# A change to a kernel

A Trainium2 kernel in Tile. Each change is traced through the code before it is run; then its result is given, and at the end why.

## The inputs

From the reference program:

~~~python
D_MODEL = 1024
BATCH = 1
SEQ = 2048
DEPTH = 1
CTX_LEN = 256
GRID_W = 64
CHUNK = 128
ROWS_PER_CHUNK = CHUNK // GRID_W
GM_HEADS = 8
GM_HEAD_DIM = 128
GM_WIDTH = GM_HEADS * GM_HEAD_DIM
SSD_HEADS = 16
SSD_HEAD_DIM = 64
SSD_WIDTH = SSD_HEADS * SSD_HEAD_DIM
SSD_STATE = 128
SSD_GROUPS = 2
SSD_HPG = SSD_HEADS // SSD_GROUPS
SSD_CONV = 5
SSD_CHUNK = 128
CONV_CH = SSD_WIDTH + 2 * SSD_GROUPS * SSD_STATE
SSD_IN_WIDTH = SSD_WIDTH + CONV_CH + 2 * SSD_HEADS
MIX_WIDTH = GM_WIDTH + SSD_WIDTH
IN_WIDTH = 2 * GM_WIDTH + SSD_IN_WIDTH
FFN_HIDDEN = -(-8 * D_MODEL // (3 * 256)) * 256
N_MOD = 6
EPS = 1e-6
kernel_name = "hybrid_gmlp_ssd_dit_block"
_first_inputs = setup_inputs
_narrow_inputs = setup_inputs
~~~

The reference program's inputs, by name, type and shape:

~~~text
x: float32 [1, 2048, 1024]
c: float32 [1, 1024]
ctx: float32 [1, 256, 1024]
c_ctx: float32 [1024]
w_ada: float32 [1, 1024, 6144]
b_ada: float32 [1, 6144]
norm1_w: float32 [1, 1024]
w_in: float32 [1, 1024, 4640]
gm_norm_w: float32 [1, 1024]
gm_ws: float32 [1, 8, 128, 128]
gm_bs: float32 [1, 8, 128]
conv_w: float32 [1, 5, 1536]
conv_b: float32 [1, 1536]
ssd_A_log: float32 [1, 2, 16]
ssd_dt_bias: float32 [1, 2, 16]
ssd_D: float32 [1, 16]
ssd_norm_w: float32 [1, 1024]
w_out: float32 [1, 2048, 1024]
norm2_w: float32 [1, 1024]
ffn_w13: float32 [1, 1024, 5632]
ffn_w2: float32 [1, 2816, 1024]
final_norm_w: float32 [1024]
~~~

## The kernel

This version passes the check below. Parts that the changes do not touch are left out, as marked.

~~~python
from contextlib import ExitStack
import concourse.bass as bass
import concourse.tile as tile
from concourse import bass_utils, mybir
from concourse._compat import with_exitstack
F32 = mybir.dt.float32
F32R = mybir.dt.float32r
I32 = mybir.dt.int32
AF = mybir.ActivationFunctionType
ALU = mybir.AluOpType
PSUM = bass.MemoryType.PSUM
P = 128
D = 1024
KT = D // P
SEQ = 2048
CTX = 256
NCH = SEQ // P
NCC = CTX // P
TB = 512
BLK = 1024
NH = 16
HD = 64
STR_P = (1, 2, 6, 5, 7, 3, 4)
AQ = {p: i for i, p in enumerate(STR_P)}
WQ = {6: 0, 5: 1, 7: 2, 3: 3}
NT2 = 18
NW4 = 5
NHL = 9
NTMA = 14
NREC = 2
NX = 8
PRE = 3
NWP = 6
SIDE = 2.74
ADA0 = 4
NSK = 2
MOD1 = (1, 0, 1, 1, 0, 1, 1, 1)
XBC_ORDER = (8, 10, 9, 11, 0, 1, 2, 3, 4, 5, 6, 7)
HID = 2816
NJ = HID // P
EPS = 1e-6
GELU_C = 0.7978845608028654
GELU_A = 0.044715
U_XBC = 0
U_U = U_XBC + 12
U_V = U_U + 8
U_Z = U_V + 8
U_O = U_Z + 8
U_F = U_O + 16
N_UNITS = U_F + 3 * NJ
V_BADA = 0
V_N1 = 48
V_N2 = 56
V_FN = 64
V_SN = 72
V_GN = 80
V_CB = 88
V_CW = 100
V_N = V_CW + 60
C_LE = 0
C_GT = 128
C_GE = 256
C_LT = 384
C_ID = 512
C_N = 640
R_X = 0
R_B = 512
R_C = 640
R_WF = 768
R_WB = 896
R_N = 1024
@with_exitstack
def kernel_body(ctx: ExitStack, tc: tile.TileContext, xT, ctxp, cc, crow, wad1, wad2, vecs, rows,
                             gmb, wall, wdt, gmw, csts, outT, dbg=None):
    nc = tc.nc
    V, S, G, PE, DMA = nc.vector, nc.scalar, nc.gpsimd, nc.tensor, nc.sync
    keep = ctx.enter_context(tc.tile_pool(name="keep", bufs=1))
    pjs = ctx.enter_context(ExitStack())
    wp = pjs.enter_context(tc.tile_pool(name="wp", bufs=NWP))
    ws = pjs.enter_context(tc.tile_pool(name="ws", bufs=2))
    ap_ = pjs.enter_context(tc.tile_pool(name="act", bufs=16))
    xi = pjs.enter_context(tc.tile_pool(name="xin", bufs=NX))
    sp = pjs.enter_context(tc.tile_pool(name="sml", bufs=8))
    psm = ctx.enter_context(tc.tile_pool(name="psm", bufs=4, space=PSUM))
    pss = ctx.enter_context(tc.tile_pool(name="pss", bufs=4, space=PSUM))
    mix = ctx.enter_context(ExitStack())
    cst = mix.enter_context(tc.tile_pool(name="cst", bufs=1))
    tpa = mix.enter_context(tc.tile_pool(name="tmpa", bufs=NTMA))
    def tma():
        return tpa.tile([P, 520], F32, name="tma", tag="tma")
    tmp = tma
    def xin():
        return xi.tile([P, 520], F32, name="xin", tag="xin")
    def sml():
        return sp.tile([P, 64], F32, name="sml", tag="sml")
    def mmp():
        return psm.tile([P, TB], F32, name="mmp", tag="mmp")
    def smp():
        return pss.tile([P, TB], F32, name="smp", tag="smp")
    def actt():
        return ap_.tile([P, 2, TB], F32R, name="actt", tag="actt")
    def bc(ap, n):
        return ap.broadcast_to(list(ap.shape[:-1]) + [n])
    rec = [[tc.dram_tile([4 if i < 4 else 2, P, R_N], F32, name=f"rec{i}{g}") for g in range(2)] for i in range(5)]
    fscr = [tc.dram_tile([1, 4 * 32 * P], F32, name=f"fscr{i}") for i in range(4)]
    hscr = [tc.dram_tile([P, D], F32, name=f"hscr{i}") for i in range(NCH)]
# ... lines 107 to 115 left out
    cc_sb = keep.tile([P, KT, 2], F32, name="cc_sb")
    DMA.dma_start(cc_sb, cc)
    vec = keep.tile([P, V_N], F32, name="vec")
    ident = keep.tile([P, P], F32, name="ident")
    ones = keep.tile([P, P], F32, name="ones")
    V.memset(ones, 1.0)
    eps_t = keep.tile([P, 1], F32, name="eps_t")
    V.memset(eps_t, EPS)
    m_sb = keep.tile([P, 48, 2], F32, name="m_sb")
    a1 = keep.tile([P, KT, 2], F32, name="a1")
    a2 = keep.tile([P, KT], F32, name="a2")
    sc_t = keep.tile([P, KT, 2], F32, name="sc_t")
    S.activation(sc_t, cc_sb, AF.Tanh, scale=0.5)
    V.scalar_tensor_tensor(out=sc_t, in0=sc_t, scalar=1.0, in1=cc_sb, op0=ALU.add, op1=ALU.mult)
    def ada_load(n):
        for _ in range(n):
            w = actt().bitcast(F32).rearrange("p a b -> p (a b)")
            DMA.dma_start(w, wad1[len(ada_w)])
            ada_w.append(w)
    def ada_mm(nb, rs):
        pr = mmp()
        for k in range(KT):
            PE.matmul(pr[0:2, :], lhsT=sc_t[:, k, :], rhs=ada_w[nb * 4 + k // 2][:, (k % 2) * TB:(k % 2 + 1) * TB], start=(k == 0), stop=(k == KT - 1))
        r = tmp()
        V.tensor_scalar(out=r[0:2, :TB], in0=pr[0:2, :], scalar1=0.5, scalar2=None, op0=ALU.mult)
        rs.append(r)
    def ada_fin(rs):
        pt = smp()
        for i in range(16):
            PE.transpose(out=pt[:, 2 * i:2 * i + 2], in_=rs[i // 4][0:2, (i % 4) * P:(i % 4 + 1) * P], identity=ident[0:2, 0:2])
        V.tensor_tensor(out=m_sb[:, 0:16, :], in0=pt[:, :32].rearrange("p (a b) -> p a b", b=2),
                        in1=bc(vec[:, V_BADA:V_BADA + 16].rearrange("p (a o) -> p a o", o=1), 2), op=ALU.add)
    def ada_rest(mk):
        sb = []
        for i in range(2):
            r, t = mk()[:, :TB], mk()[:, :TB]
            DMA.dma_start(r, crow[:, i * TB:(i + 1) * TB].broadcast_to([P, TB]))
            S.activation(t, r, AF.Tanh, scale=0.5)
            V.scalar_tensor_tensor(out=r, in0=t, scalar=1.0, in1=r, op0=ALU.add, op1=ALU.mult)
            sb.append(r)
        mr = keep.tile([P, 32, 2], F32, name="mr")
        for i in range(32):
# ... lines 158 to 163 left out
        V.tensor_tensor(out=m_sb[:, 16:48, 0], in0=mr[:, :, 0], in1=mr[:, :, 1], op=ALU.add)
        V.tensor_tensor(out=m_sb[:, 16:48, 0], in0=m_sb[:, 16:48, 0], in1=vec[:, V_BADA + 16:V_BADA + 48], op=ALU.add)
        V.scalar_tensor_tensor(out=a2, in0=m_sb[:, 32:40, 0], scalar=1.0, in1=vec[:, V_N2:V_N2 + 8], op0=ALU.add, op1=ALU.mult)
# ... lines 167 to 173 left out
    def unit(u):
        assert order[upos[1]] == u
        upos[1] += 1
        while upos[0] < min(len(order), upos[1] + PRE):
            fifo.append(load_unit(order[upos[0]]))
            upos[0] += 1
        return fifo.pop(0)
    def load_unit(u):
        st = ws.tile([P, D], F32, name="ws", tag="ws")
        DMA.dma_start(st, wall[u])
        hi = wp.tile([P, D], F32R, name="whi", tag="whi")
        lo = wp.tile([P, D], F32R, name="wlo", tag="wlo")
        S.copy(hi, st)
        V.tensor_tensor(out=lo, in0=st, in1=hi.bitcast(F32), op=ALU.subtract)
        return hi, lo
    def mm3(ps, terms, late=False):
        n = len(terms)
        if late:
            for i, (lh, ll, rh, rl) in enumerate(terms):
                PE.matmul(ps, lhsT=lh, rhs=rh, start=(i == 0), stop=False)
                PE.matmul(ps, lhsT=ll, rhs=rh, start=False, stop=False)
            for i, (lh, ll, rh, rl) in enumerate(terms):
                PE.matmul(ps, lhsT=lh, rhs=rl, start=False, stop=(i == n - 1))
            return
        for i, (lh, ll, rh, rl) in enumerate(terms):
            PE.matmul(ps, lhsT=lh, rhs=rh, start=(i == 0), stop=False)
            PE.matmul(ps, lhsT=lh, rhs=rl, start=False, stop=False)
            PE.matmul(ps, lhsT=ll, rhs=rh, start=False, stop=(i == n - 1))
    def newton(ms, w):
        y = sml()[:, :w]
        yi = y.bitcast(I32)
        a = sml()[:, :w]
        V.tensor_scalar(out=yi, in0=ms.bitcast(I32), scalar1=1, scalar2=None, op0=ALU.arith_shift_right)
        V.tensor_scalar(out=yi, in0=yi, scalar1=-1, scalar2=0x5F3759DF, op0=ALU.mult, op1=ALU.add)
        for _ in range(3):
            V.tensor_tensor(out=a, in0=y, in1=y, op=ALU.mult)
            V.scalar_tensor_tensor(out=a, in0=a, scalar=-0.5, in1=ms, op0=ALU.mult, op1=ALU.mult)
            V.scalar_tensor_tensor(out=y, in0=a, scalar=1.5, in1=y, op0=ALU.add, op1=ALU.mult)
        return y
    def rstd_of(ps, n, mk):
        rb, t = mk(), mk()
        S.activation(rb[:, :n], ps[:, :n], AF.Ln, scale=1.0 / D, bias=eps_t)
        S.activation(rb[:, :n], rb[:, :n], AF.Exp, scale=-0.5)
        V.scalar_tensor_tensor(out=t[:, :n], in0=rb[:, :n], scalar=-0.5 / D, in1=rb[:, :n], op0=ALU.mult, op1=ALU.mult)
        V.scalar_tensor_tensor(out=t[:, :n], in0=ps[:, :n], scalar=EPS * D, in1=t[:, :n], op0=ALU.add, op1=ALU.mult)
        V.scalar_tensor_tensor(out=rb[:, :n], in0=t[:, :n], scalar=1.5, in1=rb[:, :n], op0=ALU.add, op1=ALU.mult)
        return rb
    def sq_acc(acc, x, mk, eng=V):
        sq = mk()
        S.activation(sq[:, :TB], x, AF.Square)
        if acc is None:
            return sq
        eng.tensor_tensor(out=acc[:, :TB], in0=acc[:, :TB], in1=sq[:, :TB], op=ALU.add)
        return acc
    def rstd_store(acc, dst, mk):
        ps = smp()
        PE.matmul(ps, lhsT=ones, rhs=acc[:, :TB], start=True, stop=True)
        rb = rstd_of(ps, TB, mk)
        DMA.dma_start(dst, rb[0:1, :TB])
    def stats_x(tb, mk):
        acc = None
        for k in range(KT):
            t = mk()
            DMA.dma_start(t[:, :TB], xT[k * P:(k + 1) * P, tb * TB:(tb + 1) * TB])
            acc = sq_acc(acc, t[:, :TB], mk)
            yield
        yield
        rstd_store(acc, rscr[tb], mk)
        yield
    def load_rb(src, mk):
        rb = mk()
        DMA.dma_start(rb[:, :TB], src.broadcast_to([P, TB]))
        return rb
    def modulate(xt, rb, dst, eng, a, sh):
        xt, rb = xt[:, :TB], rb[:, :TB]
        hi, lo = dst[:, 0, :], dst[:, 1, :]
        if eng is V:
            V.scalar_tensor_tensor(out=xt, in0=xt, scalar=a, in1=rb, op0=ALU.mult, op1=ALU.mult)
            S.activation(hi, xt, AF.Identity, bias=sh)
            V.scalar_tensor_tensor(out=lo, in0=xt, scalar=sh, in1=hi.bitcast(F32), op0=ALU.add, op1=ALU.subtract)
        else:
            G.tensor_tensor(out=xt, in0=xt, in1=rb, op=ALU.mult)
            S.activation(hi, xt, AF.Identity, scale=a, bias=sh)
            G.tensor_scalar(out=xt, in0=xt, scalar1=a, scalar2=sh, op0=ALU.mult, op1=ALU.add)
            V.tensor_tensor(out=lo, in0=xt, in1=hi.bitcast(F32), op=ALU.subtract)
    def load_h1(tb, rb):
        hs = []
        for k in range(KT):
            t = xin()
            DMA.dma_start(t[:, :TB], xT[k * P:(k + 1) * P, tb * TB:(tb + 1) * TB])
            h = actt()
            modulate(t, rb, h, (G, V)[MOD1[k]], a1[:, k, 0:1], m_sb[:, k, 0:1])
            hs.append(h)
        return hs
    def sum_sq(xs, n, eng=V):
        acc = None
        for x in xs:
            sq = tma()
            S.activation(sq[:, :n], x, AF.Square)
            if acc is not None:
                eng.tensor_tensor(out=acc[:, :n], in0=acc[:, :n], in1=sq[:, :n], op=ALU.add)
            else:
                acc = sq
        ps = smp()
        PE.matmul(ps[:, :n], lhsT=ones, rhs=acc[:, :n], start=True, stop=True)
        return rstd_of(ps, n, tma)
    NX2 = CTX + 2
    ada_w, ada_r = [], []
    ada_load(ADA0)
    x2s = []
    for k in range(KT):
        t = xin()
        DMA.dma_start(t[:, :TB], xT[k * P:(k + 1) * P, 2 * TB:3 * TB])
        x2s.append(t[:, :TB])
    ada_load(16 - ADA0)
    DMA.dma_start(vec, vecs)
    DMA.dma_start(ident, csts[:, C_ID:C_ID + P])
    xcs = []
    for i in range(KT // 2):
        t = wp.tile([P, D], F32R, name="wlo", tag="wlo").bitcast(F32)
        DMA.dma_start(t[:, :2 * NX2], ctxp[i])
        xcs.append(t[:, :2 * NX2])
    x3t = [wp.tile([P, D], F32R, name="whi", tag="whi").bitcast(F32) for _ in range(4)]
    x3s = [x3t[k // 2][:, (k % 2) * TB:(k % 2 + 1) * TB] for k in range(KT)]
    def first_units():
        fifo.append(load_unit(order[upos[0]]))
        upos[0] += 1
    def load_x3():
        for k in range(KT):
            DMA.dma_start(x3s[k], xT[k * P:(k + 1) * P, 3 * TB:4 * TB])
    def scale(xs, rb, n, eng):
        for x in xs:
            eng.tensor_tensor(out=x, in0=x, in1=rb[:, :n], op=ALU.mult)
    ada_mm(0, ada_r)
    rb2 = sum_sq(x2s, TB)
    scale(x2s, rb2, TB, V)
    ada_mm(1, ada_r)
    ada_mm(2, ada_r)
    first_units()
    load_x3()
    first_units()
    rbc = sum_sq([t[:, i * NX2:(i + 1) * NX2] for t in xcs for i in range(2)], NX2)
    ada_mm(3, ada_r)
    ada_fin(ada_r)
    V.scalar_tensor_tensor(
        out=a1, in0=m_sb[:, 8:16, :], scalar=1.0,
        in1=bc(vec[:, V_N1:V_N1 + 8].rearrange("p (a o) -> p a o", o=1), 2), op0=ALU.add, op1=ALU.mult)
    cw = cst.tile([P, 12, 6], F32, name="cw")
    V.tensor_scalar(out=cw[:, :, 0:5], in0=vec[:, V_CW:V_CW + 60].rearrange("p (a b) -> p a b", b=5),
                    scalar1=0.5, scalar2=None, op0=ALU.mult)
    V.tensor_scalar(out=cw[:, :, 5], in0=vec[:, V_CB:V_CB + 12], scalar1=0.5, scalar2=None, op0=ALU.mult)
    masks = cst.tile([P, C_ID], F32, name="masks")
    DMA.dma_start(masks, csts[:, 0:C_ID])
    row = cst.tile([P, 80], F32, name="row")
    DMA.dma_start(row, rows.broadcast_to([P, 80]))
    wd2 = cst.tile([P, KT + 1, 2, 32], F32R, name="wd2")
    wd2f = wd2.rearrange("p a b c -> p (a b c)")
    wd = tma()[:, :(KT + 1) * 32]
    G.memset(wd[:, KT * 32:], 0.0)
    DMA.dma_start(wd[:, :KT * 32], wdt)
    wd = wd.rearrange("p (a c) -> p a c", c=32)
    S.copy(wd2[:, :, 0, :], wd)
    V.tensor_tensor(out=wd2[:, :, 1, :], in0=wd, in1=wd2[:, :, 0, :].bitcast(F32), op=ALU.subtract)
    sel = cst.tile([64, 32], F32, name="sel")
    V.tensor_tensor(out=sel, in0=ident[0:64, 0:32], in1=ident[0:64, 32:64], op=ALU.add)
    negA = cst.tile([P, 32], F32, name="negA")
    S.activation(negA, row[:, 32:64], AF.Exp)
    V.tensor_scalar(out=negA, in0=negA, scalar1=-1.0, scalar2=None, op0=ALU.mult)
    NT = NCH + NCC
    dt_sb = cst.tile([P, NT, 32], F32, name="dt_sb")
    acs = cst.tile([P, NT, 32], F32, name="acs")
    nacs = cst.tile([P, NT, 16], F32, name="nacs")
    eac = cst.tile([P, NT, 32], F32, name="eac")
    ddt = cst.tile([P, NT, 32], F32, name="ddt")
    tot = cst.tile([P, NT, 32], F32, name="tot")
    halo = cst.tile([P, 12, 2], F32, name="halo")
    def dt_block(c0, stat):
        nch = sum(n for n, _ in stat) // P
        dfs = []
        for n, xs in stat:
            pd = mmp()
            for k in range(KT):
                for h in range(2):
                    PE.matmul(pd[:, :n], lhsT=wd2f[:, k * 64:k * 64 + P], rhs=xs[k][h], start=(k == 0 and h == 0), stop=(k == KT - 1 and h == 1))
            df = tmp()
            S.copy(df[0:64, :n], pd[0:64, :n])
            dfs.append((df, n))
        yield
        ps = smp()
        i = 0
        for df, n in dfs:
            for c in range(n // P):
                PE.matmul(ps[:, i * 32:(i + 1) * 32], lhsT=df[0:64, c * P:(c + 1) * P], rhs=sel, start=True, stop=True)
                i += 1
        w = nch * 32
        r = tma()
        e = tma()
        v3 = lambda t: t[:, :w].rearrange("p (a b) -> p a b", b=32)
        V.tensor_tensor(out=v3(r), in0=v3(ps), in1=row[:, 0:32].rearrange("p (o b) -> p o b", o=1).broadcast_to([P, nch, 32]), op=ALU.add)
        S.activation(e[:, :w], r[:, :w], AF.Abs)
        S.activation(e[:, :w], e[:, :w], AF.Exp, scale=-1.0)
        S.activation(e[:, :w], e[:, :w], AF.Ln, bias=1.0)
        dt = dt_sb[:, c0:c0 + nch, :]
        V.scalar_tensor_tensor(out=dt, in0=v3(r), scalar=0.0, in1=v3(e), op0=ALU.max, op1=ALU.add)
        a = r
        V.tensor_tensor(out=v3(a), in0=dt, in1=negA.rearrange("p (o b) -> p o b", o=1).broadcast_to([P, nch, 32]), op=ALU.mult)
        f, b = slice(0, 16), slice(16, 32)
        pi, px, pt = smp(), smp(), smp()
        for pp, mf, mb in ((pi, C_LE, C_GE), (px, C_GT, C_LT)):
            PE.matmul(v3(pp)[:, :, f], lhsT=masks[:, mf:mf + P], rhs=v3(a)[:, :, f], start=True, stop=True)
            PE.matmul(v3(pp)[:, :, b], lhsT=masks[:, mb:mb + P], rhs=v3(a)[:, :, b], start=True, stop=True)
        PE.matmul(pt[:, :w], lhsT=ones, rhs=a[:, :w], start=True, stop=True)
        cs = slice(c0, c0 + nch)
        V.tensor_copy(acs[:, cs, :], v3(pi))
        V.tensor_scalar(out=nacs[:, cs, :], in0=acs[:, cs, 16:32], scalar1=-1.0, scalar2=None, op0=ALU.mult)
        for q in range(2):
            pq = smp()
            c4 = c0 + q * 4
            PE.transpose(out=pq[:, :P], in_=acs[:, c4:c4 + 4, :].rearrange("p a b -> p (a b)"), identity=ident)
            t = tma()
            S.copy(t[:, :P], pq[:, :P])
            DMA.dma_start(fscr[c4 // 4].rearrange("o (r x) -> (o r) x", x=P), t[:, :P])
        S.activation(eac[:, cs, :], v3(pi), AF.Exp)
        S.activation(ddt[:, cs, :], v3(px), AF.Exp)
        V.tensor_tensor(out=ddt[:, cs, :], in0=ddt[:, cs, :], in1=dt, op=ALU.mult)
        S.activation(tot[:, cs, :], v3(pt), AF.Exp)
    def conv(raw, ch, n):
        acc = tma()
        S.activation(acc[:, :n], raw[:, 0:n], AF.Identity, scale=cw[:, ch, 0:1], bias=cw[:, ch, 5:6])
        for j in range(1, 5):
            V.scalar_tensor_tensor(out=acc[:, :n], in0=raw[:, j:j + n], scalar=cw[:, ch, j:j + 1], in1=acc[:, :n],
                                   op0=ALU.mult, op1=ALU.add)
        th = tma()
        S.activation(th[:, :n], acc[:, :n], AF.Tanh)
        V.scalar_tensor_tensor(out=acc[:, :n], in0=th[:, :n], scalar=1.0, in1=acc[:, :n], op0=ALU.add, op1=ALU.mult)
        return acc
    def to_tok(o, n, q, ch):
        g, coff = (ch // 4, R_X + (ch % 4) * P) if ch < 8 else (ch - 8, R_B)
        nt = n // P
        ps = smp()
        for c in range(nt):
            PE.transpose(out=ps[:, c * P:(c + 1) * P], in_=o[:, c * P:(c + 1) * P], identity=ident)
        t = tma()
        S.copy(t[:, :n], ps[:, :n])
        DMA.dma_start(rec[q][g][:, :, coff:coff + P].rearrange("c p x -> p c x"),
                      t[:, :n].rearrange("p (c x) -> p c x", x=P))
    def xbc(blk, hs, hc, tail):
        tb0 = blk * 2
        bt = {}
        def convs(ch, raws, rc):
            return (conv(rc, ch, 256) if rc is not None else None), [conv(raws[j], ch, TB) for j in range(2)]
        def finish(ch, oc, os):
            if oc is not None:
                to_tok(oc, 256, 4, ch)
                yield
            for j in range(2):
                o = os[j]
                q = tb0 + j
                if ch < 10:
                    to_tok(o, TB, q, ch)
                if ch in (8, 9):
                    bt[j] = o
                if ch >= 10:
                    g = ch - 10
                    DMA.dma_start(rec[q][g][:, :, R_C:R_C + P].rearrange("c p x -> p c x"),
                                  o[:, :TB].rearrange("p (c x) -> p c x", x=P))
                    ps = smp()
                    for c in range(4):
                        cs = slice(c * P, (c + 1) * P)
                        PE.matmul(ps[:, cs], lhsT=bt[j][:, cs], rhs=o[:, cs], start=True, stop=True)
                    for roff, m in ((R_WF, C_LE), (R_WB, C_GE)):
                        t = tma()
                        V.tensor_tensor(out=t[:, :TB].rearrange("p (c x) -> p c x", x=P), in0=ps.rearrange("p (c x) -> p c x", x=P),
                                        in1=masks[:, m:m + P].rearrange("p (o x) -> p o x", o=1).broadcast_to([P, 4, P]), op=ALU.mult)
                        DMA.dma_start(rec[q][g][:, :, roff:roff + P].rearrange("c p x -> p c x"),
                                      t[:, :TB].rearrange("p (c x) -> p c x", x=P))
                yield
        def mm_ctx(ch, u, raws, rc):
            hi, lo = u
            psc = mmp()
            cs = slice(256, 258) if ch >= 10 else slice(0, 258)
            mm3(psc[:, cs], [(hi[:, k * P:(k + 1) * P], lo[:, k * P:(k + 1) * P], hc[k][:, 0, cs], hc[k][:, 1, cs]) for k in range(KT)])
            S.copy(raws[0][:, 0:2], psc[:, 256:258])
            if ch < 10:
                S.copy(rc[:, 2:258], psc[:, 0:256])
                G.memset(rc[:, 0:2], 0.0)
                G.memset(rc[:, 258:260], 0.0)
        def mm_x(ch, u, raws, j, late=False):
            hi, lo = u
            ps = mmp()
            mm3(ps, [(hi[:, k * P:(k + 1) * P], lo[:, k * P:(k + 1) * P], hs[j][k][:, 0, :], hs[j][k][:, 1, :]) for k in range(KT)], late)
            S.copy(raws[j][:, 2:514], ps)
            if j == 0:
                G.tensor_copy(raws[1][:, 0:2], raws[0][:, 512:514])
                if blk == 1:
                    G.tensor_copy(halo[:, ch, :], raws[0][:, 2:4])
            else:
                G.tensor_copy(raws[0][:, 514:516], raws[1][:, 2:4])
                if blk == 1:
                    G.memset(raws[1][:, 514:516], 0.0)
                else:
                    G.tensor_copy(raws[1][:, 514:516], halo[:, ch, :])
        def bufs(ch):
            return [xin() for _ in range(2)], (tmp() if hc is not None and ch < 10 else None)
        pre = {}
        if hc is not None:
            for ch in XBC_ORDER[:NSK]:
                pre[ch] = (unit(U_XBC + ch),) + bufs(ch)
# ... lines 482 to 485 left out
        for ch in XBC_ORDER:
            if s1 is not None:
                s3, s2 = s2, (s1[0],) + convs(*s1)
            if ch in pre:
# ... lines 490 to 492 left out
            else:
                u = unit(U_XBC + ch)
                raws, rc = bufs(ch)
                if hc is not None:
                    mm_ctx(ch, u, raws, rc)
                else:
                    G.memset(raws[0][:, 0:2], 0.0)
                for j in range(2):
                    mm_x(ch, u, raws, j)
                    yield
                    if j == 0 and s3 is not None:
                        yield from finish(*s3)
                        s3 = None
            if s3 is not None:
                yield from finish(*s3)
                s3 = None
# ... lines 509 to 514 left out
    def gelu2(ps, mk):
        s = mk()
        S.activation(s[:, :TB], ps, AF.Square, scale=GELU_A ** 0.5)
        V.scalar_tensor_tensor(out=s[:, :TB], in0=s[:, :TB], scalar=1.0, in1=ps, op0=ALU.add, op1=ALU.mult)
        S.activation(s[:, :TB], s[:, :TB], AF.Tanh, scale=GELU_C)
        V.scalar_tensor_tensor(out=s[:, :TB], in0=s[:, :TB], scalar=1.0, in1=ps, op0=ALU.add, op1=ALU.mult)
        return s
    def stat_terms(hs, c, us, off):
        j, cc_ = divmod(c, 4)
        cs = slice(cc_ * P, (cc_ + 1) * P)
        r = []
        for k in range(KT):
            hi, lo = us[k // 2]
            fs = slice((k % 2) * TB, (k % 2 + 1) * TB)
            r.append((hs[j][k][:, 0, cs], hs[j][k][:, 1, cs], hi[:, fs], lo[:, fs]))
        return r
    def proj_u(blk, hs):
        for h0 in range(0, 8, 2):
            us = [unit(U_U + h0), unit(U_U + h0 + 1)]
            for j in range(2):
                ts_ = slice((blk * 2 + j) * TB, (blk * 2 + j + 1) * TB)
                for i, (hi, lo) in enumerate(us):
                    m = tmp()
                    DMA.dma_start(m[:, :TB], mscr[h0 + i][:, ts_])
                    ps = mmp()
                    mm3(ps, [(hi[:, k * P:(k + 1) * P], lo[:, k * P:(k + 1) * P], hs[j][k][:, 0, :], hs[j][k][:, 1, :]) for k in range(KT)])
                    t = gelu2(ps, tmp)
                    V.tensor_tensor(out=t[:, :TB], in0=t[:, :TB], in1=m[:, :TB], op=ALU.mult)
                    DMA.dma_start(gmscr[h0 + i][:, ts_], t[:, :TB])
                    yield
    def proj_v(blk, hs):
        def mixing(hh, j, vh):
            ts_ = slice((blk * 2 + j) * TB, (blk * 2 + j + 1) * TB)
            for h in range(4):
                hd = hh * 4 + h
                gw = sp.tile([P, 2, P], F32, name="gw", tag="gw", bufs=2)
                DMA.dma_start(gw[:, 0, :], gmw[:, hd * P:(hd + 1) * P])
                DMA.dma_start(gw[:, 1, :], gmb[:, hd * P:(hd + 1) * P].broadcast_to([P, P]))
                ps = smp()
                for c in range(4):
                    PE.matmul(ps[:, c * P:(c + 1) * P], lhsT=vh[c][:, h * P:(h + 1) * P], rhs=gw[:, 0, :], start=True, stop=True)
                m = tmp()
                V.scalar_tensor_tensor(out=m[:, :TB].rearrange("p (c x) -> p c x", x=P), in0=ps.rearrange("p (c x) -> p c x", x=P),
                                       scalar=vec[:, V_GN + hd:V_GN + hd + 1], in1=gw[:, 1:2, :].broadcast_to([P, 4, P]),
                                       op0=ALU.mult, op1=ALU.add)
                DMA.dma_start(mscr[hd][:, ts_], m[:, :TB])
        prev = None
        for hh in range(2):
            us = [unit(U_V + hh * 4 + i) for i in range(4)]
            for j in range(2):
                vh = []
                for c in range(4):
# ... lines 567 to 575 left out
                    V.tensor_tensor(out=v[:, :TB].rearrange("p (a b) -> p a b", b=P), in0=v[:, :TB].rearrange("p (a b) -> p a b", b=P),
                                    in1=bc(r.rearrange("p (a o) -> p a o", o=1), P), op=ALU.mult)
                    vh.append(v)
                    if c == 1 and prev is not None:
                        mixing(*prev)
                    yield
# ... lines 582 to 584 left out
    def proj_z(blk, hs):
        for g in range(2):
            us = [unit(U_Z + g * 4 + i) for i in range(4)]
            for c in range(8):
                ps = mmp()
                mm3(ps, stat_terms(hs, c, us, 0))
                t = tmp()
                S.activation(t[:, :TB], ps, AF.Tanh, scale=0.5)
                V.scalar_tensor_tensor(out=t[:, :TB], in0=t[:, :TB], scalar=1.0, in1=ps, op0=ALU.add, op1=ALU.mult)
                DMA.dma_start(zscr[blk * 8 + c][:, g * TB:(g + 1) * TB], t[:, :TB])
                yield
    def state_in(rc, g, ci, d):
        xd = tma()
        o = d * 16 + g * 8
        V.tensor_tensor(out=xd[:, :TB].rearrange("p (a b) -> p a b", b=HD),
                        in0=rc[:, R_X:R_X + TB].rearrange("p (a b) -> p a b", b=HD),
                        in1=bc(ddt[:, ci, o:o + 8].rearrange("p (a o) -> p a o", o=1), HD), op=ALU.mult)
        ps = smp()
        PE.matmul(ps, lhsT=rc[:, R_B:R_B + P], rhs=xd[:, :TB], start=True, stop=True)
        return ps
    def state_step(pool, rc, g, ci, d, h):
        ps = state_in(rc, g, ci, d)
        if h is None:
            hn = pool.tile([P, TB], F32, name=f"h{d}{g}", tag=f"h{d}{g}")
            V.tensor_copy(hn, ps)
            return hn
        o = d * 16 + g * 8
        t = tma()
        V.tensor_tensor(out=t[:, :TB].rearrange("p (a b) -> p a b", b=HD), in0=h.rearrange("p (a b) -> p a b", b=HD),
                        in1=bc(tot[:, ci, o:o + 8].rearrange("p (a o) -> p a o", o=1), HD), op=ALU.mult)
        V.tensor_tensor(out=h, in0=t[:, :TB], in1=ps, op=ALU.add)
        return h
    hst = {}
    def load_rec(pool, ci, g, full):
        rc = pool.tile([P, R_N], F32, name="rec_sb", tag="rec_sb")
        w = R_N if full else R_C
        DMA.dma_start(rc[:, :w], rec[ci // 4][g][ci % 4][:, :w])
        return rc
    def ssd_ctx(rp, hp):
        for g in range(2):
            c0, c1 = load_rec(rp, 16, g, False), load_rec(rp, 17, g, False)
            for d, order in ((0, ((16, c0), (17, c1))), (1, ((17, c1), (16, c0)))):
                h = None
                for ci, rc in order:
                    h = state_step(hp, rc, g, ci, d, h)
                hst[(d, g)] = h
                yield
    def ssd_bwd(rp, hp, chunks):
        for c in chunks:
            for g in range(2):
                DMA.dma_start(hscr[c][:, g * TB:(g + 1) * TB], hst[(1, g)])
                if c > 0:
                    rc = load_rec(rp, c, g, False)
                    hst[(1, g)] = state_step(hp, rc, g, c, 1, hst[(1, g)])
                yield
    h3 = lambda t: t.rearrange("p (a b) -> p a b", b=HD)
    hv = lambda ap: bc(ap.rearrange("p (a o) -> p a o", o=1), HD)
    def y_load(rp, c, g):
        return {"rc": load_rec(rp, c, g, True)}
    def y_seg(st, c, g):
        rc = st["rc"]
        Gt = []
        for q in range(2):
            h0 = g * 8 + q * 4
            fb, bb = tma()[:, :TB], tma()[:, :TB]
            o = ((c % 4) * 32 + h0) * P
            DMA.dma_start(fb, fscr[c // 4][:, o:o + TB].broadcast_to([P, TB]))
            DMA.dma_start(bb, fscr[c // 4][:, o + 16 * P:o + 16 * P + TB].broadcast_to([P, TB]))
            A = tma()[:, :TB]
            for e in range(4):
                es = slice(e * P, (e + 1) * P)
                h = h0 + e
                S.activation(bb[:, es], bb[:, es], AF.Identity, bias=nacs[:, c, h:h + 1])
                V.scalar_tensor_tensor(out=fb[:, es], in0=fb[:, es], scalar=acs[:, c, h:h + 1], in1=bb[:, es], op0=ALU.subtract, op1=ALU.min)
                S.activation(A[:, es], rc[:, R_WF:R_WF + P], AF.Copy, scale=dt_sb[:, c, h:h + 1])
                V.scalar_tensor_tensor(out=A[:, es], in0=rc[:, R_WB:R_WB + P], scalar=dt_sb[:, c, 16 + h:17 + h], in1=A[:, es], op0=ALU.mult, op1=ALU.add)
            S.activation(fb, fb, AF.Exp)
            G.tensor_tensor(out=A, in0=A, in1=fb, op=ALU.mult)
            Gt.append(A)
            yield
        st["G"] = Gt
        if c < NCH - 1:
            xd = tma()[:, :TB]
            G.tensor_tensor(out=h3(xd), in0=h3(rc[:, R_X:R_X + TB]), in1=hv(ddt[:, c, g * 8:g * 8 + 8]), op=ALU.mult)
            st["xd"] = xd
        hb = tma()[:, :TB]
        DMA.dma_start(hb, hscr[c][:, g * TB:(g + 1) * TB])
        st["hb"] = hb
        yield
    def y_out(st, c, g, ms):
        rc, Gt, hb = st["rc"], st["G"], st["hb"]
        h = hst[(0, g)]
        py, pf, pb = smp(), smp(), smp()
        PE.matmul(pf, lhsT=rc[:, R_C:R_C + P], rhs=h, start=True, stop=True)
        PE.matmul(pb, lhsT=rc[:, R_C:R_C + P], rhs=hb, start=True, stop=True)
        for e in range(8):
            PE.matmul(py[:, e * HD:(e + 1) * HD], lhsT=Gt[e // 4][:, (e % 4) * P:(e % 4 + 1) * P],
                      rhs=rc[:, R_X + e * HD:R_X + (e + 1) * HD], start=True, stop=True)
        ya, yb = tma()[:, :TB], hb
        V.tensor_tensor(out=h3(ya), in0=h3(pf), in1=hv(eac[:, c, g * 8:g * 8 + 8]), op=ALU.mult)
        V.tensor_tensor(out=h3(yb), in0=h3(pb), in1=hv(eac[:, c, 16 + g * 8:16 + g * 8 + 8]), op=ALU.mult)
        yield
        if c < NCH - 1:
# ... lines 688 to 691 left out
        V.tensor_tensor(out=ya, in0=ya, in1=yb, op=ALU.add)
        V.tensor_tensor(out=ya, in0=ya, in1=py, op=ALU.add)
        G.tensor_tensor(out=h3(yb), in0=h3(rc[:, R_X:R_X + TB]), in1=hv(row[:, 64 + g * 8:64 + g * 8 + 8]), op=ALU.mult)
        V.tensor_tensor(out=ya, in0=ya, in1=yb, op=ALU.add)
        yield
        zt = tma()[:, :TB]
        DMA.dma_start(zt, zscr[c][:, g * TB:(g + 1) * TB])
        V.tensor_tensor(out=ya, in0=ya, in1=zt, op=ALU.mult)
        S.activation(zt, ya, AF.Square, accum_out=ms[:, g:g + 1])
        yield
        return ya
    def y_norm(ys, ms):
        V.tensor_scalar(out=ms, in0=ms, scalar1=1.0 / TB, scalar2=4 * EPS, op0=ALU.mult, op1=ALU.add)
        r = newton(ms, 2)
        for g in range(2):
            S.activation(ys[g], ys[g], AF.Copy, scale=r[:, g:g + 1])
        yield
    def y_store(ys, c):
        for g in range(2):
            ps = smp()
            for i in range(4):
                PE.transpose(out=ps[:, i * P:(i + 1) * P], in_=ys[g][:, i * P:(i + 1) * P], identity=ident)
            t = tma()[:, :TB]
            S.copy(t, ps)
            DMA.dma_start(sscr[c // 4][g * TB:(g + 1) * TB, (c % 4) * P:(c % 4 + 1) * P].rearrange("(i p) t -> p i t", p=P),
                          t.rearrange("p (i t) -> p i t", t=P))
            yield
    def ssd_y(rp):
        its = [(c, g) for c in range(NCH) for g in range(2)]
        st = {}
        st[0] = y_load(rp, *its[0])
        yield from y_seg(st[0], *its[0])
        st[1] = y_load(rp, *its[1])
        ys, ms, norm, store = [], None, None, None
        for i, (c, g) in enumerate(its):
            if i + 1 < len(its):
                yield from y_seg(st[i + 1], *its[i + 1])
            if norm is not None:
                yield from y_norm(*norm[:2])
                norm, store = None, (norm[0], norm[2])
            if g == 0:
                ys, ms = [], sml()[:, :2]
            y = yield from y_out(st.pop(i), c, g, ms)
            ys.append(y)
            if i + 2 < len(its):
                st[i + 2] = y_load(rp, *its[i + 2])
            if store is not None and g == 0:
                yield from y_store(*store)
                store = None
            if g == 1:
                norm = (ys, ms, c)
        yield from y_norm(*norm[:2])
        yield from y_store(norm[0], norm[2])
    def load_mix(tb, half):
        hj = []
        for k in range(KT):
            t = xin()
            if half == 0:
                DMA.dma_start(t[:, :TB], gmscr[k][:, tb * TB:(tb + 1) * TB])
                sn = 0.5
            else:
                DMA.dma_start(t[:, :TB], sscr[tb][k * P:(k + 1) * P, :])
                sn = vec[:, V_SN + k:V_SN + k + 1]
            a = actt()
            S.activation(a[:, 0, :], t[:, :TB], AF.Copy, scale=sn)
            V.scalar_tensor_tensor(out=a[:, 1, :], in0=t[:, :TB], scalar=sn, in1=a[:, 0, :].bitcast(F32), op0=ALU.mult, op1=ALU.subtract)
            hj.append(a)
        return hj
    def out_half(blk, half, hs):
        acc = [None, None]
        pend = None
        for m0 in range(0, 8, 2):
            us = [unit(U_O + half * 8 + m0), unit(U_O + half * 8 + m0 + 1)]
            for j in range(2):
                ts_ = slice((blk * 2 + j) * TB, (blk * 2 + j + 1) * TB)
                for i, (hi, lo) in enumerate(us):
                    m = m0 + i
                    ps = mmp()
# ... lines 770 to 773 left out
                    DMA.dma_start(x2scr[m][:, ts_], t[:, :TB])
                    if pend is not None:
                        rstd_store(*pend)
                        pend = None
# ... lines 778 to 785 left out
    def early(gen, total, lead, fn, box):
        for i in range(total):
            if i == total - lead:
                box.extend(fn())
            if next(gen, 0) is StopIteration:
                break
            yield
        yield from gen
    def run(*gens):
# ... lines 795 to 797 left out
        while len(done) < len(live):
            for i, l in enumerate(live):
                if i in done:
                    continue
                l[2] += l[1] if main[0] is not None else 1
                while l[2] >= 1:
                    l[2] -= 1
# ... lines 805 to 809 left out
    def chain(*gens):
        for g in gens:
            yield from g
    cctx = ExitStack()
    cp = cctx.enter_context(tc.tile_pool(name="ctxp", bufs=1))
    hcp = [cp.tile([P, 2, 2, NX2], F32R, name=f"hc{k}") for k in range(KT // 2)]
    hc = [hcp[k // 2][:, k % 2, :, :] for k in range(KT)]
    hs = [[], []]
    def put(x, dst, n, a, sh):
        S.activation(dst[:, 0, n], x, AF.Identity, scale=a, bias=sh)
        G.tensor_scalar(out=x, in0=x, scalar1=a, scalar2=sh, op0=ALU.mult, op1=ALU.add)
        V.tensor_tensor(out=dst[:, 1, n], in0=x, in1=dst[:, 0, n].bitcast(F32), op=ALU.subtract)
    for k in range(KT):
        h = actt()
        put(x2s[k], h, slice(0, TB), a1[:, k, 0:1], m_sb[:, k, 0:1])
        hs[0].append(h)
    for i, t in enumerate(xcs):
        ks = slice(2 * i, 2 * i + 2)
        t3 = t.rearrange("p (a b) -> p a b", a=2)
        for k in range(2):
            V.scalar_tensor_tensor(out=t3[:, k, 0:CTX], in0=t3[:, k, 0:CTX], scalar=a1[:, 2 * i + k, 1:2], in1=rbc[:, 0:CTX], op0=ALU.mult, op1=ALU.mult)
            V.tensor_scalar(out=t3[:, k, 0:CTX], in0=t3[:, k, 0:CTX], scalar1=m_sb[:, 2 * i + k, 1:2], scalar2=None, op0=ALU.add)
        V.tensor_tensor(out=t3[:, :, CTX:NX2], in0=t3[:, :, CTX:NX2],
                        in1=rbc[:, CTX:NX2].rearrange("p (o b) -> p o b", o=1).broadcast_to([P, 2, 2]), op=ALU.mult)
        V.tensor_tensor(out=t3[:, :, CTX:NX2], in0=t3[:, :, CTX:NX2], in1=bc(a1[:, ks, 0:1], 2), op=ALU.mult)
        V.tensor_tensor(out=t3[:, :, CTX:NX2], in0=t3[:, :, CTX:NX2], in1=bc(m_sb[:, ks, 0:1], 2), op=ALU.add)
        S.copy(hcp[i][:, :, 0, :], t3)
        V.tensor_tensor(out=hcp[i][:, :, 1, :], in0=t3, in1=hcp[i][:, :, 0, :].bitcast(F32), op=ALU.subtract)
    rb3 = sum_sq(x3s, TB, G)
    for k in range(KT):
        h = actt()
        V.tensor_tensor(out=x3s[k], in0=x3s[k], in1=rb3[:, :TB], op=ALU.mult)
        put(x3s[k], h, slice(0, TB), a1[:, k, 0:1], m_sb[:, k, 0:1])
        hs[1].append(h)
    def stat(hs_):
        return [(TB, [(h[:, 0, :], h[:, 1, :]) for h in hj]) for hj in hs_]
# ... lines 846 to 848 left out
    rp = mix.enter_context(tc.tile_pool(name="recp", bufs=NREC))
    hp = mix.enter_context(tc.tile_pool(name="hp", bufs=1))
    LEAD = 8
    h0 = []
    run((chain(proj_v(1, hs), proj_u(1, hs), early(proj_z(1, hs), 16, LEAD, lambda: [load_h1(j, load_rb(rscr[j], tmp)) for j in range(2)], h0)), 1),
        (chain(ssd_ctx(rp, hp), ssd_bwd(rp, hp, range(15, 7, -1)), stats_x(0, tma), stats_x(1, tma), ada_rest(tma)), 1.4))
    hs = h0
    for _ in xbc(0, hs, None, dt_block(0, stat(hs))):
        pass
# ... lines 858 to 867 left out
    hlp = ctx.enter_context(tc.tile_pool(name="hlp", bufs=1, reuse_waits="tile"))
    t2p = ctx.enter_context(tc.tile_pool(name="t2p", bufs=NT2, reuse_waits="tile"))
    w4p = ctx.enter_context(tc.tile_pool(name="w4p", bufs=NW4, reuse_waits="tile"))
    hlw = ctx.enter_context(tc.tile_pool(name="hlw", bufs=NHL, reuse_waits="tile"))
    def t2():
        return t2p.tile([P, TB], F32, name="t2", tag="t2")
    def w4():
        return w4p.tile([P, D], F32, name="w4", tag="w4")
    def hl4():
        return hlw.tile([P, D], F32R, name="hl4", tag="hl4")
    def split(x, hi, lo, eng=V):
        S.copy(hi, x)
        eng.tensor_tensor(out=lo, in0=x, in1=hi.bitcast(F32), op=ALU.subtract)
    def sub(o, a, b, eng):
        eng.tensor_tensor(out=o, in0=a, in1=b, op=ALU.subtract)
    def add(o, a, b, eng):
        eng.tensor_tensor(out=o, in0=a, in1=b, op=ALU.add)
    A0, A1 = slice(0, TB), slice(TB, D)
    def prep_hl(blk):
        hl = {(p, k): hlp.tile([P, 2, TB], F32R, name=f"hl{p}_{k}", tag=f"hl{p}_{k}") for p in STR_P for k in range(4)}
        rb = []
        for j in range(2):
            r = t2()
            DMA.dma_start(r, r2scr[blk * 2 + j].broadcast_to([P, TB]))
            rb.append(r)
        def gen():
            for k in range(4):
                h = {}
                for q in (0, 1):
                    for j in range(2):
# ... lines 898 to 900 left out
                        V.scalar_tensor_tensor(out=x, in0=x, scalar=a2[:, kk:kk + 1], in1=rb[j], op0=ALU.mult, op1=ALU.mult)
                        S.activation(x, x, AF.Identity, bias=m_sb[:, 24 + kk, 0:1])
                        h[q, j] = x
                def put2(p, x, eng=V):
                    t = hl[p, k]
                    split(x, t[:, 0, :], t[:, 1, :], eng)
                put2(1, h[0, 0])
                put2(2, h[1, 0])
# ... lines 909 to 921 left out
    def f1_load(jj):
        u, g = w4(), w4()
        DMA.dma_start(u, wall[U_F + 3 * jj + 1])
        DMA.dma_start(g, wall[U_F + 3 * jj])
        return u, g
# ... lines 927 to 944 left out
    def f1_mm(ps, w, hl, p, first):
        hi, lo = w[p]
        for k in range(4):
            ms_ = slice(k * P, (k + 1) * P)
            t = hl[p, k]
            PE.matmul(ps, lhsT=hi[:, ms_], rhs=t[:, 0, :], start=first and k == 0, stop=False, skip_group_check=not first)
            PE.matmul(ps, lhsT=hi[:, ms_], rhs=t[:, 1, :], start=False, stop=False, skip_group_check=not first)
            PE.matmul(ps, lhsT=lo[:, ms_], rhs=t[:, 0, :], start=False, stop=k == 3, skip_group_check=not first)
    def w2_sums(i):
        a, b = w4(), w4()
        DMA.dma_start(a, wall[U_F + 3 * (2 * i) + 2])
        DMA.dma_start(b, wall[U_F + 3 * (2 * i + 1) + 2])
        s1, s2, s4 = t2(), t2(), t2()
        add(s1, a[:, A1], b[:, A1], G)
        sub(s2, s1, a[:, A0], G)
        sub(s4, b[:, A0], s2, G)
        sub(a[:, A1], a[:, A0], a[:, A1], G)
        for q, s in ((5, s1), (6, s2), (3, s4), (7, a[:, A1])):
            DMA.dma_start(wscr[i][WQ[q]], s)
# ... lines 964 to 968 left out
        def stage_x(t):
            s = st[t] = {"A": mmp(), "B": smp()}
            f1_mm(s["A"], ws_[t], hl, 1, True)
            s["s1"] = t2()
            S.copy(s["s1"], s["A"])
            f1_mm(s["B"], ws_[t], hl, 2, True)
            add(s["s1"], s["B"], s["s1"], V)
        def stage_y(t):
            s = st[t]
            s["C"] = smp()
            f1_mm(s["A"], ws_[t], hl, 6, False)
            s["u2"] = t2()
            S.copy(s["u2"], s["A"])
            f1_mm(s["C"], ws_[t], hl, 5, True)
            s["c22"] = t2()
            S.copy(s["c22"], s["C"])
            f1_mm(s["A"], ws_[t], hl, 7, False)
            add(s["c22"], s["A"], s["c22"], V)
            S.activation(s["c22"], s["c22"], AF.Silu)
# ... lines 988 to 1019 left out
    def ffn2(blk, side):
        NK = NJ // 2
# ... lines 1022 to 1025 left out
        def load(n):
            p, i = steps[n]
            w = raw[n] = w4()
            DMA.dma_start(w[:, A0], ascr[blk][i][AQ[p]])
            if p in WQ:
                src_ = wscr[i][WQ[p]]
            else:
                hh, c = {1: (2 * i, A0), 2: (2 * i + 1, A0), 4: (2 * i + 1, A1)}[p]
                src_ = wall[U_F + 3 * hh + 2][:, c]
            DMA.dma_start(w[:, A1], src_)
        def prep(n):
            w = raw.pop(n)
            hi, lo = hl4(), hl4()
            split(w, hi, lo)
            rdy[n] = (hi, lo)
        def upd(p, m):
            j, mo = {1: (0, 0), 2: (0, 0), 6: (1, 0), 3: (1, 0), 5: (1, 4), 7: (1, 4), 4: (0, 4)}[p]
            if (j, mo + m) not in x2:
                x = x2[j, mo + m] = t2()
                DMA.dma_start(x, x2scr[mo + m][:, (blk * 2 + j) * TB:(blk * 2 + j + 1) * TB])
            x = x2[j, mo + m]
            V.scalar_tensor_tensor(out=x, in0=bank[p][m], scalar=m_sb[:, 40 + mo + m, 0:1], in1=x, op0=ALU.mult, op1=ALU.add)
        acc = [None, None]
        LD, PP = 4, 2
# ... lines 1050 to 1080 left out
    def final(blk, j, x2, acc):
        ts_ = slice((blk * 2 + j) * TB, (blk * 2 + j + 1) * TB)
        ps = smp()
        PE.matmul(ps, lhsT=ones, rhs=acc[:, :TB], start=True, stop=True)
        rb = rstd_of(ps, TB, t2)
        for k in range(KT):
            x = x2[j, k]
            V.scalar_tensor_tensor(out=x, in0=x, scalar=vec[:, V_FN + k:V_FN + k + 1], in1=rb[:, :TB], op0=ALU.mult, op1=ALU.mult)
            DMA.dma_start(outT[k * P:(k + 1) * P, ts_], x)
    def slow(g, skip, every):
        for _ in range(skip):
            yield
        for _ in g:
            for _ in range(every):
                yield
# ... lines 1096 to 1106 left out
    def col(a):
        return np.ascontiguousarray(a.reshape(-1, P).T)
    def stat_units(w):
        k, n = w.shape
        return w.reshape(KT, P, n // P, P).transpose(2, 1, 0, 3).reshape(n // P, P, KT * P)
    def move_units(w):
        return w.reshape(4, 2, P, 2, TB).transpose(3, 0, 2, 1, 4).reshape(8, P, 2 * TB)
# ... lines 1114 to 1130 left out
    cs = np.zeros((P, C_N), np.float32)
# ... lines 1132 to 1147 left out
def kernel(**inputs):
# ... lines 1149 to 1154 left out
    for name, a in lay.items():
        arrays[f"in_{name}_dram"] = a
        args.append(nc.dram_tensor(f"in_{name}_dram", a.shape, mybir.dt.from_np(a.dtype), kind="ExternalInput").ap())
    args.append(nc.dram_tensor("out_0_dram", (D, SEQ), F32, kind="ExternalOutput").ap())
# ... lines 1159 to 1163 left out
~~~

## The check

Each version is built for the chip and then run in the instruction-level simulator with its race detector on. The run must end, and the outputs must be finite and agree with the reference within bounds. A version can fail by a data race, a semaphore race, a deadlock, NaN or inf, wrong values, a read of memory that it has not written, or a refusal by the build. The simulator fills memory that was never written with NaN and refuses most reads of bytes that still belong to an earlier tile. Tile gives a tile its slot at its first write; tiles of one tag take their slots in the order in which the code first writes them, while other ready work may be reordered; a deadlock over slots is found when the kernel is built.

## Change 1, to the kernel above

~~~diff
--- before.py
+++ after.py
@@ -39,6 +39,8 @@
 HID = 2816
 NJ = HID // P
 EPS = 1e-6
+TINY = 1e-37
+HUGE = 3e38
 GELU_C = 0.7978845608028654
 GELU_A = 0.044715
 U_XBC = 0
@@ -342,7 +344,7 @@
     NT = NCH + NCC
     dt_sb = cst.tile([P, NT, 32], F32, name="dt_sb")
     acs = cst.tile([P, NT, 32], F32, name="acs")
-    nacs = cst.tile([P, NT, 16], F32, name="nacs")
+    nacs = cst.tile([P, NT, 32], F32, name="nacs")
     eac = cst.tile([P, NT, 32], F32, name="eac")
     ddt = cst.tile([P, NT, 32], F32, name="ddt")
     tot = cst.tile([P, NT, 32], F32, name="tot")
@@ -385,7 +387,9 @@
         PE.matmul(pt[:, :w], lhsT=ones, rhs=a[:, :w], start=True, stop=True)
         cs = slice(c0, c0 + nch)
         V.tensor_copy(acs[:, cs, :], v3(pi))
-        V.tensor_scalar(out=nacs[:, cs, :], in0=acs[:, cs, 16:32], scalar1=-1.0, scalar2=None, op0=ALU.mult)
+        V.tensor_scalar(out=v3(e), in0=dt, scalar1=TINY, scalar2=None, op0=ALU.max)
+        S.activation(e[:, :w], e[:, :w], AF.Ln)
+        V.tensor_tensor(out=nacs[:, cs, :], in0=v3(e), in1=acs[:, cs, :], op=ALU.subtract)
         for q in range(2):
             pq = smp()
             c4 = c0 + q * 4
@@ -650,17 +654,20 @@
             o = ((c % 4) * 32 + h0) * P
             DMA.dma_start(fb, fscr[c // 4][:, o:o + TB].broadcast_to([P, TB]))
             DMA.dma_start(bb, fscr[c // 4][:, o + 16 * P:o + 16 * P + TB].broadcast_to([P, TB]))
-            A = tma()[:, :TB]
             for e in range(4):
                 es = slice(e * P, (e + 1) * P)
                 h = h0 + e
-                S.activation(bb[:, es], bb[:, es], AF.Identity, bias=nacs[:, c, h:h + 1])
-                V.scalar_tensor_tensor(out=fb[:, es], in0=fb[:, es], scalar=acs[:, c, h:h + 1], in1=bb[:, es], op0=ALU.subtract, op1=ALU.min)
-                S.activation(A[:, es], rc[:, R_WF:R_WF + P], AF.Copy, scale=dt_sb[:, c, h:h + 1])
-                V.scalar_tensor_tensor(out=A[:, es], in0=rc[:, R_WB:R_WB + P], scalar=dt_sb[:, c, 16 + h:17 + h], in1=A[:, es], op0=ALU.mult, op1=ALU.add)
-            S.activation(fb, fb, AF.Exp)
-            G.tensor_tensor(out=A, in0=A, in1=fb, op=ALU.mult)
-            Gt.append(A)
+                S.activation(fb[:, es], fb[:, es], AF.Exp, bias=nacs[:, c, h:h + 1])
+            for e in range(4):
+                es = slice(e * P, (e + 1) * P)
+                h = h0 + e + 16
+                S.activation(bb[:, es], bb[:, es], AF.Exp, bias=nacs[:, c, h:h + 1])
+            for x, r in ((fb, R_WF), (bb, R_WB)):
+                x3 = x.rearrange("p (e t) -> p e t", t=P)
+                V.scalar_tensor_tensor(out=x3, in0=x3, scalar=HUGE, in1=rc[:, r:r + P].rearrange("p (o t) -> p o t", o=1).broadcast_to([P, 4, P]),
+                                       op0=ALU.min, op1=ALU.mult)
+            V.tensor_tensor(out=fb, in0=fb, in1=bb, op=ALU.add)
+            Gt.append(fb)
             yield
         st["G"] = Gt
         if c < NCH - 1:
@@ -735,7 +742,7 @@
             ys.append(y)
             if i + 2 < len(its):
                 st[i + 2] = y_load(rp, *its[i + 2])
-            if store is not None and g == 0:
+            if store is not None and g == 1:
                 yield from y_store(*store)
                 store = None
             if g == 1:
~~~

### Trace

1. The hunks, in order.
 - Constants TINY and HUGE are added.
 - `nacs` widens from `[P, NT, 16]` to `[P, NT, 32]` in `cst`.
 - `dt_block`: one `V.tensor_scalar` becomes a max into `e`, a Ln on `e`, and a subtract into `nacs`.
 - `y_seg`: the `A` tile (tag tma) goes. `fb` and `bb` each get four Exp activations with a `nacs` bias, one `scalar_tensor_tensor` against `rc[:, R_WF..]` or `rc[:, R_WB..]`, then a sum into `fb`, and `Gt` holds `fb`.
 - `ssd_y`: `y_store` moves from g == 0 to g == 1.

2. Space. `nacs` grows by 18·16·4 = 1152 bytes per partition. Bytes while `ctxp` is open:
 - wp 12·4096 = 49152, ws 8192, act 16·4096 = 65536, xin 8·2080 = 16640;
 - sml 2048, gw 2048, tma 14·2080 = 29120;
 - cst, new: 288 + 2048 + 320 + 2304 + 128 + 128 + 5·2304 + 2304 + 96 = 19136;
 - keep, with 32-byte padding: about 2560; ctxp 4·4128 = 16512.

 The sum is 210944. The Trainium skill puts the usable size at about 208 KiB, or 212992, which leaves about 2048. Afterwards recp and hp take 8192 + 8192 = 16384, less than ctxp. The printed tiles fit; lines 107 to 115 are left out.

3. `dt_block`. Does `e` still hold something needed when `V.tensor_scalar(out=v3(e), in0=dt, ...)` overwrites it? Its last reader is `in1=v3(e), op0=ALU.max`, which produces `dt` earlier on the same code path, so the overwrite is an ordinary tracked reuse. `r` now holds `a`, which the matmuls read; `e` is separate. `acs[:, cs, :]` is written by `V.tensor_copy` just before the subtract. The `e[:, :w]` view and the `v3(e)` view cover the same bytes, w = nch·32. For nch = 8, w = 256, inside 520.

4. Values of `nacs`. The new content is ln(max(dt, 1e-37)) − acs, for all 32 columns. dt ≥ 0, so the logarithm is at least about −85 and finite. The old `nacs` held −acs for the backward half, read in `y_seg` at index h; the new reads use h for forward and h + 16 for backward, at most 8 + 4 + 3 + 16 = 31. No printed reader expects the old layout. Lines 688 to 691 of `y_out` are left out.

5. Algebra. The old code formed (WF·dt_f + WB·dt_b)·exp(min(acs_f[t] − acs_f[s], acs_b[t] − acs_b[s])). WF carries mask C_LE, so it is nonzero for s ≤ t; WB carries C_GE. acs_f falls along t and acs_b rises, so min picks forward for t > s, backward for t < s, and 0 at t = s. The new code forms WF·exp(acs_f[t] − acs_f[s] + ln dt_f) + WB·exp(the backward term). For t > s only WF survives, and at t = s both survive with factor dt. The two forms agree on all three cases. Rounding ln dt − acs costs about one ulp of acs, near 1e-5 for acs of some hundreds, which is small.

6. Can the dead half make NaN? There the exponent is positive and Exp may overflow to +inf. The following instruction takes min with 3e38 first, which is finite in fp32 (below 3.4e38), then multiplies by a mask product that is exactly 0, giving 0. On the live half the exponent is at most ln dt, so the min does nothing. An intermediate inf in `fb` is therefore possible but never reaches an output. The stated criterion asks for finite outputs; whether an intermediate inf is refused cannot be read from the code. This stays a residual risk.

7. Operand legality. The bias is a `[P,1]` SBUF slice. The scalar_tensor_tensor takes two SBUF tensors both starting at partition 0, so the skill's rule on two SBUF inputs starting in different quadrants is not met. The zero-step `broadcast_to([P, 4, P])` is used the same way by the WF/WB writer in `xbc`. In and out coincide exactly. R_WF and R_WB are loaded because `y_load` calls `load_rec(..., True)`.

8. Lifetime of `fb`. It now lives until the `py` matmuls in `y_out`, exactly as `A` did. Those read `Gt[e // 4][:, (e % 4) * P:...]`; `fb` is `[:, :TB]`, same shape. The producer moved from GpSimd to Vector, and Tile derives that dependency.

9. `y_store` order. First trips: (0,0) and (0,1) have store None, and norm is set at (0,1). At (1,0) norm runs and store = chunk 0; at (1,1) `y_store` emits it after `y_out`, and only then is norm set for chunk 1. At (15,0) chunk 14 is normalised, at (15,1) stored; the tail handles chunk 15. Each chunk is stored once, and none overwritten while pending.

10. Slots of tma, 14. Now `ys` of the previous chunk lives one iteration longer. At the end of `y_seg` in (c,1): ys(c−1) 2, ys(c) 1, st[i] 4 (two G, xd, hb), st[i+1] 4, making 11. Before the change the worst was at (c,0): 2 + 4 + 4 = 10. Inside q = 1 the new count is 3 + 4 + G0 + fb + bb = 10. In `y_out`, `ya` is taken after the `py` reads of st[i]'s G tiles, so 3 + hb + xd + 4 + ya = 10. Thus the generator alone stays within 14.

11. Does a concurrent generator need more than 3? `proj_u` holds m and the gelu tile, 2, none across its yield: 13. `proj_z` holds 1. `proj_v` holds at most `sq` and `m`, 2, none across its yield: 13. `out_half` may hold two `acc` tiles plus t and a square; its pool and the `run` call (lines 770 to 785, 858 to 867) are left out. A deadlock there is possible but not shown.

12. Does a later store miss a reader? `load_mix(tb, 1)` reads `sscr[tb]`. Chunk 7's store moves later by one (c,g) iteration, about 7 yields. If a half-1 load is emitted while `ssd_y` still runs, it could precede the write. That schedule sits in the left-out lines, so this too remains open.

13. PSUM. `y_store` takes one `smp()` at a time, after `py, pf, pb` have had their reads emitted. Four banks serve this as before.

14. Weighing. Every printed line closes as correct. The riskiest new access is the possibly infinite Exp result, closed by `op0=ALU.min` with HUGE before the multiply by zero. The open risks, in order, are slot pressure from the delayed store, its later DRAM write, and refusal of an intermediate inf. None follows from a printed line, so the forecast is that the version passes.

Verdict before the run: it passes the check (chance of passing: 62 in 100).

### Result

The version produced NaN or inf.

~~~text
NonfiniteError: dt.float32@tma_6830_set:[[520, 128], [1, 128]]_acted has 3775 nonfinite elements, 23.040771484375%
~~~

## Trying a fix

Step 6 names this fault. The message's `tma_6830_set` is one 128-by-128 slice that Exp writes in `y_seg`; 3775 of its 16384 elements are the 23.04%. The repair must bound the exponent before Exp, for `fb` and `bb` alike; `ALU.min` afterwards is too late.

~~~diff
--- before.py
+++ after.py
@@ -41,5 +41,5 @@
 EPS = 1e-6
 TINY = 1e-37
-HUGE = 3e38
+ECAP = 80.0
 GELU_C = 0.7978845608028654
 GELU_A = 0.044715
@@ -658,13 +658,13 @@
                 es = slice(e * P, (e + 1) * P)
                 h = h0 + e
-                S.activation(fb[:, es], fb[:, es], AF.Exp, bias=nacs[:, c, h:h + 1])
+                V.tensor_scalar(out=fb[:, es], in0=fb[:, es], scalar1=nacs[:, c, h:h + 1], scalar2=ECAP, op0=ALU.add, op1=ALU.min)
             for e in range(4):
                 es = slice(e * P, (e + 1) * P)
                 h = h0 + e + 16
-                S.activation(bb[:, es], bb[:, es], AF.Exp, bias=nacs[:, c, h:h + 1])
+                V.tensor_scalar(out=bb[:, es], in0=bb[:, es], scalar1=nacs[:, c, h:h + 1], scalar2=ECAP, op0=ALU.add, op1=ALU.min)
             for x, r in ((fb, R_WF), (bb, R_WB)):
+                S.activation(x, x, AF.Exp)
                 x3 = x.rearrange("p (e t) -> p e t", t=P)
-                V.scalar_tensor_tensor(out=x3, in0=x3, scalar=HUGE, in1=rc[:, r:r + P].rearrange("p (o t) -> p o t", o=1).broadcast_to([P, 4, P]),
-                                       op0=ALU.min, op1=ALU.mult)
+                V.tensor_tensor(out=x3, in0=x3, in1=rc[:, r:r + P].rearrange("p (o t) -> p o t", o=1).broadcast_to([P, 4, P]), op=ALU.mult)
             V.tensor_tensor(out=fb, in0=fb, in1=bb, op=ALU.add)
             Gt.append(fb)
~~~

With the exponent at most 80, Exp gives at most about 5.5e34, finite in fp32, and the masked zero removes it. Live exponents are at most ln dt, so the cap leaves them alone. No tile is added, and the earlier run got past the build, which speaks against a slot deadlock. The later `y_store` against a half-1 `load_mix`, in left-out scheduling, remains the main risk that the first fault may hide. Chance of passing: 83 in 100.

The patched version passed the check.

The run confirms that bounding the exponent before Exp cures the fault: no inf is formed, where the failing version formed one and left the clamp to a later instruction. It also shows that the later `y_store` and the slot counts pass this check. It does not show that 80.0 is needed exactly, and the patched version was not run on a chip. The patch gives up the bias fused into Exp, adding eight Vector instructions for each `q`, which is sixteen per `y_seg`.

## Why change 1 failed

The check refuses NaN or inf in an intermediate tile too, so the result of an activation such as Exp must be finite when it is written. Fp32 Exp overflows once its exponent passes about 88, and a min in a later instruction comes after that write.

The kernel before the change took `op1=ALU.min` of the forward and backward differences before Exp, so the exponent stayed at or below about zero.

On a chip (not run), the failing version's arithmetic would clamp inf to 3e38 and multiply by zero. Likely only the checker objects.

The trace in hindsight. Step 6 reached the exact place and then let it go, leaving refusal of the inf as something that "cannot be read from the code". Yet the check lists NaN or inf as a failure of its own, beside wrong values, and step 6 read it as a rule on outputs.

Step 6 also never put a size on the exponent, although step 5 had spoken of `acs` of some hundreds; and its "the exponent is positive" is too broad, since ln dt can be negative near the diagonal. `acs` is a running sum of dt times negA over 128 tokens, and nothing in the printed code bounds the dead-half difference below 88. The new HUGE clamp itself shows that overflow was expected.

Step 14 then called the risk "closed by `op0=ALU.min`", although that instruction runs after the Exp has written its output. Its "None follows from a printed line" is false too: the printed Exp lines leave the exponent unbounded, and the check lists inf as a failure. It also ranked slot pressure and the delayed store ahead of this risk; the patched version keeps that store at g == 1, adds no tile, and passes.

The space sum recounts to 210944 bytes, and the slot counts of step 10 hold on the printed lines.

To carry over. When a change replaces a bound taken before Exp with a clamp after it, work out the largest exponent on the masked half: under a check that rejects inf on the way, a later min and a multiply by zero come too late.
